# A change to a kernel

A Trainium2 kernel in Tile. Each change is traced through the code before it is run; then its result is given, and at the end why.

## The inputs

From the reference program:

~~~python
D_MODEL = 2048
BATCH = 1
SEQ = 256
DEPTH = 1
CHUNK = 64
N_MEM = 256
HG_WIDTH = D_MODEL // 2
HG_KDIM = 128
HG_HEADS = HG_WIDTH // HG_KDIM
HG_VDIM = HG_WIDTH // HG_HEADS
LRU_WIDTH = D_MODEL // 2
LRU_BLOCKS = 8
LRU_BLOCK = LRU_WIDTH // LRU_BLOCKS
CONV_WIDTH = 4
LRU_C = 8.0
XA_HEADS = 4
XA_HEAD_DIM = D_MODEL // XA_HEADS
D_FF = 256 * ((8 * D_MODEL // 3 + 255) // 256)
N_BRANCH = 2
IN_COLS = 4 * HG_WIDTH + 2 * LRU_WIDTH + N_BRANCH * D_MODEL
EPS = 1e-6
kernel_name = 'hybrid_hgrn2_rglru_gated_merge_macaron'
~~~

The reference program's inputs, by name, type and shape:

~~~text
x: float32 [1, 256, 2048]
mem: float32 [1, 256, 2048]
ffn1_norm: float32 [1, 2048]
ffn1_w_up: float32 [1, 2048, 11264]
ffn1_w_down: float32 [1, 5632, 2048]
mix_norm: float32 [1, 2048]
w_in: float32 [1, 2048, 10240]
b_gate: float32 [1, 2, 2048]
hgrn_lb_logits: float32 [2, 1024]
hgrn_norm: float32 [1, 1024]
conv_w: float32 [1, 4, 1024]
conv_b: float32 [1, 1024]
lru_wa: float32 [1, 8, 128, 128]
lru_ba: float32 [1, 1024]
lru_wx: float32 [1, 8, 128, 128]
lru_bx: float32 [1, 1024]
lru_lambda: float32 [1, 1024]
w_branch_a: float32 [1, 1024, 2048]
w_branch_b: float32 [1, 1024, 2048]
w_out: float32 [1, 2048, 2048]
xattn_norm: float32 [1, 2048]
mem_norm: float32 [1, 2048]
xattn_wq: float32 [1, 2048, 2048]
xattn_wkv: float32 [1, 2048, 4096]
xattn_wo: float32 [1, 2048, 2048]
ffn2_norm: float32 [1, 2048]
ffn2_w_up: float32 [1, 2048, 11264]
ffn2_w_down: float32 [1, 5632, 2048]
final_norm: float32 [2048]
~~~

## The kernel

This version passes the check below. Parts that the changes do not touch are left out, as marked.

~~~python
from contextlib import ExitStack, contextmanager
from itertools import count
import concourse.bass as bass
import concourse.tile as tile
from concourse import mybir
from concourse._compat import with_exitstack
F32 = mybir.dt.float32
F32R = mybir.dt.float32r
ACT = mybir.ActivationFunctionType
ALU = mybir.AluOpType
P = 128
T = 256
D = 2048
KT = D // P
DFF = 5632
FT = DFF // P
NG = DFF // 512
EPS = 1e-6
HEADS = 4
HD = D // HEADS
LEVELS = [1, 2, 4, 8, 16, 32, 64]
BACC = {"dynamic_dma_scratch_size": 1024}
VEC = {}
_at = 0
for _name, _n in [
    ("ffn1_norm", 16), ("mix_norm", 16), ("xattn_norm", 16), ("mem_norm", 16),
    ("ffn2_norm", 16), ("hgrn_norm", 8), ("lb0", 8), ("lb1", 8), ("lam", 8), ("conv_w", 32),
    ("conv_b", 8), ("ba", 8), ("bx", 8),
    ("ident", P), ("masks", 32 + 16 * 5),
]:
    VEC[_name] = (_at, _n)
    _at += _n
NVEC = _at
PAD = 16
FIRST = [
    "p0 p1 p2 p3 p4 p5 p6 p7",
    "m0 f1 m2 f3 f5 m4 f7 m6",
    "m0 f1 m2 f3 f5 m4 f7 m6",
    "f1 f3 M0 f4 f2 M6 f5 f7",
    "f1 a3 f0 a4 f2 a5 a6 f7",
    "f1 a3 f0 a4 f2 a5 a6 f7",
    "f1 a3 f0 a4 f2 a5 a6 f7",
    "f1 a3 f0 a4 f2 a5 a6 f7",
    "f1 a3 f0 a4 f2 a5 a6 f7",
    "f1 a3 f0 a4 f2 a5 a6 f7",
    "f1 a3 f0 a4 f2 a5 a6 f7",
]
KINDS = {"p": "plain", "m": "mixed", "M": "mixed", "f": "fast", "a": "fast"}
def first(g):
    return [(KINDS[e[0]], g, int(e[1])) for e in FIRST[g].split()]
def ffn_order(every=False):
    out = [("mixed" if p > 5 else "fast", 0, p) for p in range(8)] if every else first(0)
    down = [("down", 0, 1, c, 0) for c in range(4)]
    for g in range(1, NG):
        if every:
            out += [("fast", g, p) for p in (1, 3, 4, 0, 2, 5, 6, 7)]
        else:
            out += first(g)
        if g > 2 and g % 2:
            down = [("down", g - 2, 2, c, b) for c in range(4) for b in (g - 2, g - 1)]
        n = 2 if g < 3 else 4
        out, down = out + down[:n], down[n:]
    return out + [("down", NG - 2, 2, c, b) for c in range(4) for b in (NG - 2, NG - 1)]
def adds(name, e):
    return name == "ffn1" and e[0] == "fast" and f"a{e[2]}" in FIRST[e[1]]
def sums_ready(name, e):
    made = {0:(),1:(6,),2:(5,7),3:(5,7)}.get(e[1], (0, 5, 7) if e[1] % 2 else (0, 3, 5, 7))
    return name == "ffn2" and e[0] == "fast" and e[2] not in made
@with_exitstack
def block_kernel(ctx: ExitStack, tc: tile.TileContext, xT, xin, memT, vec, gfin, bgate, lruw, wu1, wd1, win, wv,
                 wg, wab, wout, wq, wk, wvm, wo, wu2, wd2, out_):
    nc = tc.nc
    pe, dve, act, sp = nc.tensor, nc.vector, nc.scalar, nc.sync
    def pool(name, bufs, **kw):
        return ctx.enter_context(tc.tile_pool(name=name, bufs=bufs, **kw))
# ... lines 76 to 85 left out
    def scope(**pools):
        with ExitStack() as inner:
            for name, bufs in pools.items():
                scoped[name] = inner.enter_context(tc.tile_pool(name=name, bufs=bufs, reuse_waits="tile"))
            yield
            for name in pools:
                del scoped[name]
    def slot(dt=F32, name="slot"):
        return slots.tile([P, 1024], dt, name=name, tag="slot")
    def t1(name="t1"):
        return scoped["tmp"].tile([P, T], F32, name=name, tag="t1")
    def bank(name="acc"):
        return psum.tile([P, 512], F32, name=name, tag="acc")
    vt = const.tile([P, NVEC], F32, name="vt")
    small_n = VEC["ident"][0]
    def col(name, i=0, n=1):
        a = VEC[name][0] + i
        return vt[:, a:a + n]
    ones = const.tile([P, P], F32, name="ones")
    dve.memset(ones, 1.0)
    warm = bank("warm")
    for _ in range(7):
        pe.matmul(warm[:, :P], ones, ones, start=True, stop=True)
    eps = const.tile([P, 1], F32, name="eps")
    ones_r = const.tile([P, P], F32R, name="onesr")
    xt = [const.tile([P, 4 * T], F32, name=f"x{q}") for q in range(4)]
    x = [xt[k // 4][:, (k % 4) * T:(k % 4 + 1) * T] for k in range(KT)]
    ident = col("ident", 0, P)
    done = {}
    def split(h, l, raw):
        done["high"] = act.activation(h, raw, ACT.Copy).ins
        done["low"] = dve.tensor_tensor(out=l, in0=raw, in1=h.bitcast(F32), op=ALU.subtract).ins
    def split_tiles():
        return hp.tile([P, 2048], F32R, name="h", tag="h"), lp.tile([P, 2048], F32R, name="l", tag="l")
    plan, ahead, made_ahead = [], [], []
    orders = {"ffn1": ffn_order(), "ffn2": ffn_order(every=True)}
    def plan_ffn(name, wu, wd):
        for e in orders[name]:
            src = wd[e[4], e[3]] if e[0] == "down" else wu[e[1], e[2]]
            kind = "fast" if e[0] == "fast" else "added" if name == "ffn1" and e[0] == "mixed" and f"M{e[2]}" in FIRST[e[1]] else "plain"
            if e[0] == "down" and 0 < e[4] < NG - 1 and e[4] % 2 == 0 and e[3] % 2:
                kind = "added"
            if adds(name, e):
                kind = "fast added"
            if name == "ffn2" and kind == "fast" and e[1] < 4:
                kind = "fast early"
            if sums_ready(name, e):
                kind = "ready"
                t = kept.tile([P, 2048], F32, name=f"t{e[1]}_{e[2]}")
                made_ahead.append((src, t))
                src = src, t
            plan.append(((name,) + e, src, kind))
    def plan_columns(name, w, which):
        plan.extend(((name, i), w[i], "plain") for i in which)
    def plan_rows(name, w, g):
        plan.extend(((name, g, kq), w[g, kq], "plain") for kq in range(w.shape[1]))
    plan_ffn("ffn1", wu1, wd1)
    first_middle = len(plan)
    for hf in range(2):
        for base in (8, 0):
# ... lines 146 to 156 left out
    for name, w in (("mv", wvm), ("o", wo)):
        for g in range(4):
            plan_rows(name, w, g)
    first_second = len(plan)
    plan_ffn("ffn2", wu2, wd2)
    head, rest = [], {}
    def make_ahead(src, to):
        t = scoped["prep"].tile([P, 2048], F32, name="prep", tag="prep")
        nc.gpsimd.dma_start(t, src)
        yield
        b = [t[:, i * 512:(i + 1) * 512] for i in range(4)]
        with tc.issue_after(done["low"]):
            for o, x, y in ((1, 0, 1), (0, 0, 2), (2, 2, 1), (3, 3, 2)):
                dve.tensor_tensor(out=b[o], in0=b[x], in1=b[y], op=ALU.subtract)
        nc.gpsimd.dma_start(to, t)
        yield
    under_way = []
    def beside(i):
        if under_way and (i >= under_way[0][0] or "prep" not in scoped):
            next(under_way.pop(0)[1])
        if made_ahead and "prep" in scoped and i >= turn[0] and i < first_second - 4:
            turn[0] = i + (3 + len(made_ahead) % 2 if "scores" in scoped else 3 if len(made_ahead) % 3 else 2)
            steps = make_ahead(*made_ahead.pop(0))
            next(steps)
            under_way.append((i + (2 if "scores" in scoped else 3), steps))
    turn = [first_middle + 2]
    planned = count()
    in_turn = ExitStack()
    def weights(*key):
        while plan and len(ahead) < 2:
            i = next(planned)
            k, src, kind = plan.pop(0)
            if i == 0:
                in_turn.enter_context(tc.manual_schedule(engines={sp.engine, act.engine, dve.engine}))
            if i == 0:
                begun.append(raw_tile())
                act.dma_start(begun[0][:, :512], in_blocks(src, 512)[:P])
            if i < len(head):
                head[i]()
            if plan and plan[0][2] == "added":
                begun.append(begin_added(plan[0][1]))
            ahead.append((k, prepare(src, kind, 4 if i < 4 else 1)))
            if i in rest:
                rest[i]()
            beside(i)
            if i == 7:
                in_turn.close()
        k, w = ahead.pop(0)
        assert k == key, (k, key)
        return w
    begun = []
    loads = count()
    def in_blocks(src, n):
        return src.rearrange("p (a n) -> (p a) n", n=n)
    def raw_tile():
        if "raw2" in scoped and next(loads) % 5 > 2:
            return scoped["raw2"].tile([P, 2048], F32, name="raw2", tag="raw2")
        if "raw1" in scoped and next(loads) % 4 == 3:
            return scoped["raw1"].tile([P, 2048], F32, name="raw1", tag="raw1")
        return rawp.tile([P, 2048], F32, name="raw", tag="raw")
    def begin_added(src):
        raw = raw_tile()
        l = lp.tile([P, 2048], F32R, name="l", tag="l")
        sp.dma_start(raw, src)
        act.activation(l, raw, ACT.Copy, scale=-1.0)
        nc.gpsimd.dma_start(l, src, accum_op=ALU.add)
        return raw, l
    def prepare(src, kind, cuts=1):
        if kind == "added":
            raw, l = begun.pop(0)
            h = hp.tile([P, 2048], F32R, name="h", tag="h")
            done["high"] = act.activation(h, raw, ACT.Copy).ins
            return h, l
        first = cuts > 1 and len(pairs1) == 1
        raw = begun.pop(0) if first else raw_tile()
        n = 2048 // cuts
        if kind == "plain":
            h, l = split_tiles()
            for a in range(0, 2048, n):
                if a or not first:
                    sp.dma_start(raw[:, a:a + n], in_blocks(src, n)[a // n * P:][:P] if cuts > 1 else src)
                if first and not a:
                    dve.tensor_scalar(out=h[:, :n], in0=raw[:, :n], scalar1=1.0, scalar2=None, op0=ALU.mult)
                    remainder(0)
                    done["low"] = dve.tensor_tensor(out=l[:, :n], in0=raw[:, :n], in1=h[:, :n].bitcast(F32),
                                                    op=ALU.subtract).ins
                else:
                    split(h[:, a:a + n], l[:, a:a + n], raw[:, a:a + n])
                if first and a == n:
                    sp.dma_start(opening[0][:, 272:], block(272, 256))
                    rounded(1)
                    remainder(1)
            return h, l
        if kind == "ready":
            src, t = src
            sp.dma_start(raw[:, 512:], src[:, 512:])
            td = raw_tile()
            sp.dma_start(td, t)
        else:
            sp.dma_start(raw, src)
            early = kind == "fast early"
            if early:
                td = slot(name="td")
            elif "raw2" in scoped:
                td = raw_tile()
            else:
                td = scoped["wide"].tile([P, 2048], F32, name="td", tag="wide")
            third, fourth = (raw[:, :512], raw[:, 512:1024]) if early else (td[:, 1024:1536], td[:, 1536:])
            two = [v[:, a:a + 1024].rearrange("p (i n) -> p i n", i=2) for v, a in ((td, 0), (raw, 512))]
            dve.tensor_tensor(out=two[0], in0=raw[:, None, :512].broadcast_to([P, 2, 512]), in1=two[1],
                              op=ALU.subtract)
            dve.tensor_tensor(out=third, in0=raw[:, 1024:1536], in1=td[:, :512], op=ALU.subtract)
            if not early:
                dve.tensor_tensor(out=fourth, in0=raw[:, 1536:], in1=third, op=ALU.subtract)
        h, l = split_tiles()
        if kind != "fast added":
            split(h[:, 512:], l[:, 512:], raw[:, 512:])
        else:
            act.activation(l[:, 512:], raw[:, 512:], ACT.Copy, scale=-1.0)
            nc.gpsimd.dma_start(l[:, 512:], src[:, 512:], accum_op=ALU.add)
            done["high"] = act.activation(h[:, 512:], raw[:, 512:], ACT.Copy).ins
        halves = [td[:, a:a + 1024] for a in ((0,) if kind == "fast early" else (0, 1024))]
        if kind == "fast early":
            dve.tensor_tensor(out=fourth, in0=raw[:, 1536:], in1=third, op=ALU.subtract)
            halves.append(raw[:, :1024])
        th = hp.tile([P, 2048], F32R, name="h", tag="h")
        if "wide" in scoped:
            tl = scoped["wide"].tile([P, 2048], F32R, name="tl", tag="wide")
        else:
            tl = lp.tile([P, 2048], F32R, name="tl", tag="l")
        for a, t in zip((0, 1024), halves):
            split(th[:, a:a + 1024], tl[:, a:a + 1024], t)
        return (h, l), (th, tl)
    def product(xs, *ws, late=()):
        accs = [bank() for _ in ws]
        def part(acc, w, ks):
            h, l = w
            for k in ks:
                pe.matmul(acc, h[:, k * P:(k + 1) * P], xs[k], start=k == 0, stop=False)
            flush(late)
            for k in ks:
                done["product"] = pe.matmul(acc[:, :T], l[:, k * P:(k + 1) * P], xs[k][:, :T], start=False,
                                            stop=k == KT - 1).ins
        parts = [range(KT)] if len(ws) == 1 else [range(KT - 4), range(KT - 4, KT)]
        for ks in parts:
            for acc, w in zip(accs, ws):
                part(acc, w, ks)
        return accs
    def two_ahead(xs, name, i, at, late=()):
        if i == at:
            both = product(xs, weights(name, i), weights(name, i + 1), late=late)
            two_ahead.next = both[1]
            return both[0]
        return two_ahead.next if i == at + 1 else product(xs, weights(name, i))[0]
    def rows_product(accs, xs, w, k0, first, last):
        terms = [(xs[k0 + j], t, j) for j in range(4) for t in range(2)]
        h, l = ([v[:, j * 512:(j + 1) * 512] for j in range(4)] for v in w)
        for x, t, j in terms:
            pe.matmul(accs[t], x[:, t * P:][:, :P], h[j], start=first and j == 0, stop=False)
            pe.matmul(accs[t], x[:, T + t * P:][:, :P], h[j], start=False, stop=False)
        for x, t, j in terms:
            done["product"] = pe.matmul(accs[t], x[:, t * P:][:, :P], l[j], start=False, stop=last and j == 3).ins
    def flush(late):
        while late:
            late.pop(0)()
    def summed(acc, out=None, by=None):
        lo = t1("lo")
        act.activation(lo, acc[:, T:], ACT.Copy)
        out = t1("sum") if out is None else out
        dve.tensor_tensor(out=out, in0=acc[:, :T], in1=lo, op=ALU.add)
        if by is not None:
            dve.tensor_tensor(out=out, in0=out, in1=by, op=ALU.mult)
        return out
    class Operands:
        def __init__(self):
            self.tiles = []
            self.cur = None
        def new(self):
            if len(self.tiles) % 2 == 0:
                self.cur = slot(F32R, "ops")
            t = self.cur[:, (len(self.tiles) % 2) * 512:][:, :512]
            self.tiles.append(t)
            return t
        def add(self, src, gain=None):
            t = self.new()
            if gain is None:
                act.activation(t[:, :T], src, ACT.Copy)
                dve.tensor_tensor(out=t[:, T:], in0=src, in1=t[:, :T].bitcast(F32), op=ALU.subtract)
            else:
                act.activation(t[:, :T], src, ACT.Copy, scale=gain)
                dve.scalar_tensor_tensor(out=t[:, T:], in0=src, scalar=gain, in1=t[:, :T].bitcast(F32),
                                         op0=ALU.mult, op1=ALU.subtract)
            return t
        def add_two(self, acc):
            a = self.new()
            self.new()
            ov = self.cur.rearrange("p (z s c) -> p z s c", z=2, s=2)
            av = acc.rearrange("p (z c) -> p z c", z=2)
            act.activation(ov[:, :, 0], av, ACT.Copy)
            dve.tensor_tensor(out=ov[:, :, 1], in0=av, in1=ov[:, :, 0].bitcast(F32), op=ALU.subtract)
    class Squares:
        def __init__(self):
            self.ss = None
        def add(self, src):
            if self.ss is None:
                self.ss = scoped["norms"].tile([P, T], F32, name="ss", tag="ss", bufs=1)
                act.activation(self.ss, src, ACT.Square)
            else:
                s = t1("sq")
                act.activation(s, src, ACT.Square)
                dve.tensor_tensor(out=self.ss, in0=self.ss, in1=s, op=ALU.add)
        def rstd(self):
            acc = bank()
            pe.matmul(acc[:, :T], ones, self.ss, start=True, stop=True)
            std = t1("std")
            act.activation(std, acc[:, :T], ACT.Sqrt, bias=eps, scale=1.0 / D)
            r = scoped["norms"].tile([P, T], F32, name="rstd", tag="rstd")
            dve.reciprocal(out=r, in_=std)
            return r
        def rstd_tokens(self):
            acc = bank()
            for t in range(2):
                pe.matmul(acc[:, t:t + 1], self.ss[:, t * P:(t + 1) * P], ones[:, :1], start=True, stop=True)
            std = small.tile([P, 2], F32, name="stdt", tag="stdt")
            act.activation(std, acc[:, :2], ACT.Sqrt, bias=eps, scale=1.0 / D)
            r = small.tile([P, 2], F32, name="rtok", tag="rtok")
            dve.reciprocal(out=r, in_=std)
            return r
    FFN1_POOLS = dict(wide=3, hd=1, xd=2, raw1=1)
    FFN2_POOLS = dict(wide=2, raw2=2, hid=1, hd=1)
    class TokenSquares:
        def __init__(self):
            self.ss = small.tile([P, 8 + PAD], F32, name="sst", tag="sst")[:, :8]
        def add(self, c, ts=range(2), by_vector=False):
            for t in ts:
                name = "hd" if "hd" in scoped else "tmp2"
                junk = scoped[name].tile([P, 512], F32, name="junk", tag=name)
                x, o = xt[c][:, t * 512:(t + 1) * 512], self.ss[:, t * 4 + c:t * 4 + c + 1]
                if by_vector:
                    dve.tensor_tensor(out=junk, in0=x, in1=x, op=ALU.mult)
                    dve.tensor_reduce(out=o, in_=junk, axis=mybir.AxisListType.X, op=ALU.add)
                else:
                    act.activation(junk, x, ACT.Square, accum_out=o)
        def rstd_tokens(self, ts=range(2)):
            std = small.tile([P, 2], F32, name="stdt", tag="stdt")
            r = small.tile([P, 2], F32, name="rtok", tag="rtok")
            a, n = ts[0], len(ts)
            s, q = std[:, a:a + n], r[:, a:a + n]
            dve.tensor_reduce(out=s, in_=self.ss[:, 4 * a:4 * (a + n)].rearrange("p (t c) -> p t c", t=n),
                              axis=mybir.AxisListType.X, op=ALU.add)
            act.activation(s, s, ACT.Sqrt, bias=eps, scale=1.0 / D)
            dve.reciprocal(out=q, in_=s)
            return r
    def root_ready(x):
        root = small.tile([P, 1], F32, name="root", tag="root")
        act.activation(root, x[:, :1], ACT.Abs)
        act.activation(root, root, ACT.Sqrt)
    def by_feature(r):
        diag = t1("diag")
        for t in range(2):
            dve.tensor_scalar(out=diag[:, t * P:(t + 1) * P], in0=ident, scalar1=r[:, t:t + 1], scalar2=None,
                              op0=ALU.mult)
        acc = bank()
        pe.matmul(acc[:, :T], ones, diag, start=True, stop=True)
        o = scoped["norms"].tile([P, T], F32, name="rstd", tag="rstd")
        act.activation(o, acc[:, :T], ACT.Copy)
        return o
    def turned(tile, which=range(2)):
        accs = [bank() for _ in which]
        for y, acc in zip(which, accs):
            for z in range(2):
                for t in range(2):
                    pe.transpose(acc[:, z * T + t * P:][:, :P], tile[:, t * 512 + (2 * y + z) * P:][:, :P], ident)
        return accs
    def normed(ops, c, gain):
        accs = turned(xt[c])
        for m in range(4):
            ops.add(accs[m // 2][:, m % 2 * T:][:, :T], col(gain, 4 * c + m))
    BOTH = [0, 2, 4, 6]
    xd = []
    def scaled(g, a, gain, k):
        for z in range(2):
            act.activation(g[:, z * T:][:, :T], a[:, z * T:(z + 1) * T], ACT.Copy, scale=gain(k + z))
    def operand_pairs(src, gain, q, xg, out, every=False, made=None):
        for a in src:
            i = len(out)
            g = xg[:, i * 512:(i + 1) * 512]
            if made:
# ... lines 445 to 448 left out
                split(h[:, :512], l[:, :512], g)
            less = None if i else (h[:, 512:768], l[:, 512:768])
            if every:
                less = None
                if q == 3:
                    if not i:
                        xd.append(slot(F32R, "xd"))
                    less = [xd[-1][:, a:a + 256] for a in (512 * i, 512 * i + 256)]
            elif 2 * q + i in BOTH:
                n = 512 * (BOTH.index(2 * q + i) % 2)
                if not n:
                    xd.append(scoped["xd"].tile([P, 1024], F32R, name="xd", tag="xd"))
                less = [xd[-1][:, a:a + 256] for a in (n, n + 256)]
            out.append(((h, l), less))
        def sums(which=((0, "less"), (0, "sums"), (1, "less"), (1, "sums"))):
            s = slot(name="xs")
            for i, ((h, l), less) in enumerate(out):
                a = [xg[:, i * 512 + j * P:][:, :P] for j in range(4)]
                def made(h, l, n, at, terms):
                    o = [s[:, at + j * P:][:, :P] for j in range(n)]
                    for j, (x, y, op) in enumerate(terms(o)):
                        dve.tensor_tensor(out=o[j], in0=x, in1=y, op=op)
                    split(h, l, s[:, at:at + n * P])
                if less and (i, "less") in which:
                    made(*less, 2, 0, lambda o: ((a[0], a[1], ALU.subtract), (a[2], a[3], ALU.subtract)))
                if (every or i or 2 * q in BOTH) and (i, "sums") in which:
                    if not every and not i and len(which) > 1:
                        s = slot(name="xs")
                    made(h[:, 512:], l[:, 512:], 4, 512 * i,
                         lambda o: ((a[1], a[3], ALU.add), (o[0], a[0], ALU.subtract),
                                    (a[1], a[0], ALU.subtract), (a[2], o[1], ALU.subtract)))
        return sums
    held = []
    def three(products, last=0, hold=False, early=0):
        high = [(acc, ah, bh, start) for acc, (ah, al), (bh, bl), start, _ in products]
        low = [(acc, al, bh, False) for acc, (ah, al), (bh, bl), _, _ in products]
        if early:
            for i in range(0, len(high), 2):
                for acc, a, b, start in high[i:i + 2] + low[i:i + 2]:
                    pe.matmul(acc, a, b, start=start, stop=False)
                if i < early:
                    for acc, (ah, _), (_, bl), _, _ in products[i:i + 2]:
                        pe.matmul(acc, ah, bl, start=False, stop=False)
            high, low, products = [], [], products[early:]
        for acc, a, b, start in [m for pair in zip(high, low) for m in pair]:
            pe.matmul(acc, a, b, start=start, stop=False)
        for acc, (ah, al), (bh, bl), _, stop in held + products[last:] + ([] if hold else products[:last]):
            pe.matmul(acc, ah, bl, start=False, stop=stop)
        held[:] = products[:last] if hold else []
    def part(pair, i, n):
        return [v[:, i * n:(i + 1) * n] for v in pair]
    PRODUCTS = {
        "fast": [(0, 1, 0), (2, 3, 1), (7, 2, 2), (4, 4, 3), (6, 5, 4), (5, 6, 5), (3, 7, 6)],
        "ready": [(0, 1, 0), (2, 3, 1), (7, 2, 2), (4, 5, 3), (6, 4, 4), (5, 6, 5), (3, 7, 6)],
        "mixed": [(0, 1, 1), (2, 3, 1), (1, 1, 6), (3, 3, 6), (1, 0, 3), (3, 2, 3), (-1, 0, 2), (-2, 2, 2)],
        "plain": [(0, 0, 1), (1, 0, 2), (0, 1, 0), (1, 1, 3), (2, 2, 1), (3, 2, 2), (2, 3, 0), (3, 3, 3)],
    }
    def ffn(name, pairs, sq, then, begin=(), sums=()):
        order = orders[name]
        uses = {}
        for e in order:
            if e[0] != "down":
                for i, (_, _, n) in enumerate(PRODUCTS[e[0]]):
                    uses.setdefault((e[1], n), []).append((e[2], i))
        hids, accs = {}, {}
        late = []
        rstd = None
        def activate(sg, gate, up, t):
            act.activation(sg, gate, ACT.Silu, scale=rstd[:, t:t + 1])
            dve.scalar_tensor_tensor(out=sg, in0=up, scalar=rstd[:, t:t + 1], in1=sg, op0=ALU.mult, op1=ALU.mult)
        def turn(g, hid):
            for y in range(2):
                acc = bank()
                for z in range(2):
                    for t in range(2):
                        pe.transpose(acc[:, z * T + t * P:][:, :P], hid[t][:, (2 * y + z) * P:][:, :P], ident)
                o = slot(F32R, "hidop")
                ov = o.rearrange("p (z s c) -> p z s c", z=2, s=2)
                av = acc.rearrange("p (z c) -> p z c", z=2)
                act.activation(ov[:, :, 0], av, ACT.Copy)
                dve.tensor_tensor(out=ov[:, :, 1], in0=av, in1=ov[:, :, 0].bitcast(F32), op=ALU.subtract)
                hids[2 * g + y] = o
        def tick():
            for i in range(len(late)):
                n, f = late.pop(0)
                if n > 1:
                    late.append((n - 1, f))
                else:
                    f()
        for at, e in enumerate(order):
            w = weights(name, *e)
            kind = e[0]
            following = order[at + 1][0] if at + 1 < len(order) else None
            if kind != "down":
                g, p = e[1:]
                fast = kind == "fast"
                products = []
                for i, (a, b, n) in enumerate(PRODUCTS["ready" if sums_ready(name, e) else kind]):
                    u = uses[g, n]
                    if u[0] == (p, i):
                        accs[n] = bank()
                    own, less = pairs[p]
                    products.append((accs[n], part(own, a, P) if a >= 0 else part(less, -1 - a, P), part(w[b // 4] if fast else w, b % 4, 512),
                                     u[0] == (p, i), u[-1] == (p, i)))
                three(products, 3 if adds(name, e) else 0, adds(name, e) and p == 6,
                      4 if at == 0 and name == "ffn1" else 0)
                last = at + 1 == len(order) or order[at + 1][1] != g or following == "down"
                ends = kind != "plain" and uses[g, 0][-1][0] == p
                if ends or last:
                    if ends or kind == "plain":
                        if "hid" in scoped:
                            ev = [scoped[n].tile([P, 1024], F32, name=n, tag=n) for n in ("hid", "hd")]
                            e0, e3, e1, e2 = (v[:, i:i + 512] for v in ev for i in (0, 512))
                        else:
                            ev = scoped["wide"].tile([P, 2048], F32, name="ev", tag="wide")
                            e0, e1, e2, e3 = (ev[:, i * 512:(i + 1) * 512] for i in range(4))
                        if rstd is None:
                            with tc.issue_after(done["high"]):
                                rstd = sq.rstd_tokens()
                if ends:
                    act.activation(e0, accs[0], ACT.Copy)
                    dve.tensor_tensor(out=e1, in0=accs[5], in1=e0, op=ALU.add)
                    dve.tensor_tensor(out=e2, in0=accs[4], in1=e1, op=ALU.add)
                if last:
                    if kind == "plain":
                        activate(e0, accs[0], accs[1], 0)
                        activate(e3, accs[3], accs[2], 1)
                    else:
                        for o, n, x in ((e0, 1, e0), (e1, 3, e1), (e1, 2, e1)):
                            dve.tensor_tensor(out=o, in0=accs[n], in1=x, op=ALU.add)
                        activate(e0, e0, e1, 0)
                        for o, n, x in ((e3, 6, e2), (e2, 3, e2)):
                            dve.tensor_tensor(out=o, in0=accs[n], in1=x, op=ALU.add)
                        activate(e3, e3, e2, 1)
                    late.append((4 if g else 2, lambda g=g, hid=(e0, e3): turn(g, hid)))
            else:
                first, n, c, block = e[1:]
                if block == first:
                    accs["down"] = [bank(), bank()]
                for t in range(2):
                    products = []
                    for k in range(4):
                        a = hids[2 * block + k // 2][:, k % 2 * 512:][:, :512]
                        products.append((accs["down"][t], (a[:, t * P:][:, :P], a[:, T + t * P:][:, :P]),
                                         part(w, k, 512), block == first and k == 0, block == first + n - 1 and k == 3))
                    three(products)
                    if block == first + n - 1:
                        o = xt[c][:, t * 512:(t + 1) * 512]
                        done["residual"] = dve.scalar_tensor_tensor(out=o, in0=accs["down"][t], scalar=0.5, in1=o,
                                                                    op0=ALU.mult, op1=ALU.add).ins
                        if block == NG - 1:
                            then(c, t)
# ... lines 601 to 607 left out
    def gain1(k):
        return opening[0][:, k:k + 1]
    def block(a, n):
        return xT[a * P:(a + n) * P].rearrange("(p n) -> p n", p=P)
    def rounded(z):
        act.activation(opening[1][:, z * T:][:, :T], opening[0][:, 16 + z * T:][:, :T], ACT.Copy, scale=gain1(z))
    def remainder(z):
        dve.scalar_tensor_tensor(out=opening[2][:, z * T:][:, :T], in0=opening[0][:, 16 + z * T:][:, :T],
                                 scalar=gain1(z), in1=opening[1][:, z * T:][:, :T].bitcast(F32), op0=ALU.mult,
                                 op1=ALU.subtract)
# ... lines 618 to 639 left out
        sums = operand_pairs([src[:, a:a + 512]], gain1, q, xg, out)
# ... lines 641 to 643 left out
    def head_residual(i):
        for c in (2 * i, 2 * i + 1):
            for t in range(2):
                sp.dma_start(xt[c][:, t * 512:(t + 1) * 512], xin[t * P:(t + 1) * P, c * 512:(c + 1) * 512])
            sq1.add(c, by_vector=c == 3)
        if i:
            sp.dma_start(vt[:, small_n:NVEC], vec[:, small_n:])
    head += [lambda p=p: head_x(p) for p in range(8)]
    def early_sums():
        scaled(xq[0][1], opening[0][:, 16:], gain1, 0)
        for which in ((1, "sums"), (0, "less")):
            sums1[0]((which,))
    after = {}
    for i, at in enumerate((6, 6)):
        after.setdefault(at, []).append(lambda i=i: head_residual(i))
    after.setdefault(3, []).append(early_sums)
    for q, at in ((1, 7), (2, 8), (3, 9)):
        after.setdefault(at, []).append(lambda q=q: sums1[q](((0, "less"), (1, "sums"))))
    rest.update((at, lambda fs=fs: [f() for f in fs]) for at, fs in after.items())
    def late_sums(q):
        with tc.issue_after(done["low"]):
            sums1[q](((0, "sums"),))
    for q, i in ((1, 16), (2, 17), (3, 26)):
        rest[i] = lambda q=q: late_sums(q)
    def first_sums():
        (h, l), _ = pairs1[0]
        s = slot(name="xs")
        a, o = ([s[:, n + j * P:][:, :P] for j in range(4)] for n in (0, 512))
        with tc.issue_after(done["low"]):
            dve.tensor_tensor(out=s[:, :512], in0=h[:, :512].bitcast(F32), in1=l[:, :512].bitcast(F32), op=ALU.add)
            for j, (x, y, op) in enumerate(((a[1], a[3], ALU.add), (o[0], a[0], ALU.subtract),
                                            (a[1], a[0], ALU.subtract), (a[2], o[1], ALU.subtract))):
                dve.tensor_tensor(out=o[j], in0=x, in1=y, op=op)
            split(h[:, 512:], l[:, 512:], s[:, 512:])
    rest[33] = first_sums
    par = const.tile([P, 96], F32, name="par")
    lb, oml, c8, nc8 = (par[:, i * 8:(i + 1) * 8] for i in range(4))
    w = [par[:, 32 + i * 8:40 + i * 8] for i in range(8)]
    def parameters():
# ... lines 683 to 686 left out
        act.activation(w[1], w[1], ACT.Exp)
        last = act.activation(w[2], w[2], ACT.Exp).ins
        dve.tensor_tensor(out=w[2], in0=w[1], in1=w[2], op=ALU.add)
        dve.reciprocal(out=w[2], in_=w[2])
        dve.tensor_tensor(out=lb, in0=w[1], in1=w[2], op=ALU.mult)
        dve.tensor_scalar(out=oml, in0=lb, scalar1=-1.0, scalar2=1.0, op0=ALU.mult, op1=ALU.add)
        with tc.issue_after(last):
            act.activation(w[3], lam, ACT.Abs)
            act.activation(w[3], w[3], ACT.Exp, scale=-1.0)
# ... lines 696 to 710 left out
    def to_mix(c, t):
# ... lines 712 to 714 left out
        if c == 0:
            with tc.issue_after(done["residual"]):
                parameters()
        if c == 2:
# ... lines 719 to 723 left out
    with scope(**FFN1_POOLS):
        ffn("ffn1", pairs1, sq1, to_mix)
    middle = ExitStack()
    middle.enter_context(scope(tmp=6, tmp2=1, norms=2))
    parts = middle.enter_context(ExitStack())
    parts.enter_context(scope(scores=1, extra=2, prep=2))
    xs = xs2.tiles
    side = []
    def pump(n):
        while n > 0 and side:
            try:
                with tc.issue_after(done["product"]):
                    n -= n if next(side[0]) else 1
            except StopIteration:
                side.pop(0)
    def heads(t):
        return t.rearrange("p (h t) -> p h t", h=4)
    Q, F, G, XB, GB = ({} for _ in range(5))
    v = [scoped["extra"].tile([P, 1024], F32, name=f"v{t}", tag="extra") for t in range(2)]
    rs = {}
    def proj(i):
        acc = two_ahead(xs, "in", i, 8, late2)
        if not rs:
            rs["t"] = sq2.rstd_tokens()
            rs["f"] = by_feature(rs["t"])
        return acc
    def unit_silu(to, base, i):
        hf, h = divmod(i, 4)
        if h == 0:
            to[hf] = slot(name="silu")
        s = summed(proj(base + i), by=rs["f"])
        o = heads(to[hf])[:, h]
        act.activation(o, s, ACT.Sigmoid)
        dve.tensor_tensor(out=o, in0=o, in1=s, op=ALU.mult)
    def unit_f(i):
        hf, h = divmod(i, 4)
        if h == 0:
            F[hf] = slot(name="f")
        s = summed(proj(8 + i), by=rs["f"])
        o = heads(F[hf])[:, h]
        act.activation(s, s, ACT.Sigmoid)
        dve.tensor_scalar(out=o, in0=s, scalar1=oml[:, i:i + 1], scalar2=lb[:, i:i + 1], op0=ALU.mult, op1=ALU.add)
    def unit_plain(to, base, i):
        hf, h = divmod(i, 4)
        if h == 0:
            to[hf] = slot(name="plain")
        summed(proj(base + i), out=heads(to[hf])[:, h], by=rs["f"])
    vacc = {}
    def unit_v(g, kq):
        if kq == 0:
            vacc[g] = [bank(), bank()]
        rows_product(vacc[g], xs, weights("v", g, kq), 4 * kq, kq == 0, kq == 3)
        if kq == 3:
            for t in range(2):
                act.activation(v[t][:, g * 512:(g + 1) * 512], vacc[g][t], ACT.Copy, scale=rs["t"][:, t:t + 1])
# ... lines 779 to 785 left out
        accs = vacc["gate", g]
# ... lines 787 to 793 left out
    Y = {}
    S = scoped["scores"].tile([P, 3 * 512], F32, name="S", tag="S")
    dve.memset(S[:, :1024], 0.0)
    def hgrn(hf):
# ... lines 798 to 804 left out
        def within(n, out):
            acc, wide = bank(), 16 if n else 32
            for i in range(8):
                for b in range(4):
                    at = i // 4 * P + b * 32
                    r = qv[:, i % 4, at:at + 32]
                    if n:
                        r = r.rearrange("p (j two n) -> p j two n", two=2, n=n)[:, :, 1]
                    pe.matmul(acc[b * 32:(b + 1) * 32, i * wide:(i + 1) * wide], kv[:, i % 4, at:at + 32], r,
                              start=True, stop=True)
            m = col("masks", 32 + 16 * (n.bit_length() - 1), 16) if n else col("masks", 0, 32)
# ... lines 816 to 822 left out
        tots = slot(name="tots")
        tot, at = f, 0
        for n in LEVELS:
            if n >= 32:
                acc = bank()
                for g in range(2):
                    for h in range(4):
                        i = g * 4 + h
                        for a in range(0, P, 2 * n):
                            s = g * P + a
                            pe.matmul(acc[a:a + n, i * n:(i + 1) * n], kv[:, h, s:s + n], qv[:, h, s + n:s + 2 * n],
                                      start=True, stop=True)
                for a in range(0, P, 2 * n):
# ... lines 836 to 854 left out
            if n < 64:
                new = tots[:, at:at + 512 // n]
                at += 512 // n
                dve.tensor_tensor(out=new, in0=pairs[:, :, 0], in1=pairs[:, :, 1], op=ALU.mult)
                tot = new
        acc = bank()
        for h in range(4):
            pe.matmul(acc[:, h * P:(h + 1) * P], kv[:, h, :P], qv[:, h, P:], start=True, stop=True)
        act.activation(S[:, 1024:], acc, ACT.Copy)
        yield True
        y = Y["a", hf] = slot(name="ya")
        for pair in range(2):
            os, squares = [], []
            for z in range(2):
                h = pair * 2 + z
                c = (hf * 4 + h) * P
                o = bank()
                pe.matmul(o[:, :T], v[0][:, c:c + P], Sv[:, ::2, h, :], start=True, stop=False)
                pe.matmul(o[:, P:T], v[1][:, c:c + P], Sv[:, 1, h, :], start=False, stop=True)
                os.append(o)
                s, h = t1("osq"), scoped["tmp"].tile([P, T], F32R, name="osqh", tag="t1")
                act.activation(s, o[:, :T], ACT.Square)
                act.activation(h, s, ACT.Copy)
                l = scoped["tmp"].tile([P, T], F32R, name="osql", tag="t1")
                dve.tensor_tensor(out=l, in0=s, in1=h.bitcast(F32), op=ALU.subtract)
                squares.append((h, l))
            yield True
            ss = bank()
            for z in range(2):
                for i, s in enumerate(squares[z]):
                    pe.matmul(ss[:, z * T:(z + 1) * T], ones_r, s, start=i == 0, stop=i == 1)
            std = scoped["tmp2"].tile([P, 512], F32, name="ostd", tag="part")
            act.activation(std, ss, ACT.Sqrt, bias=eps, scale=1.0 / P)
# ... lines 888 to 897 left out
    def room():
        while under_way:
            next(under_way.pop(0)[1])
        parts.close()
        parts.enter_context(scope(prep=3))
        return
        yield
    def lru(hf):
# ... lines 906 to 918 left out
        for to, wi, bias in ((r, 0, "ba"), (i, 4, "bx")):
            for n in range(4):
                if n % 2 == 0:
                    acc = bank()
                pe.matmul(acc[:, n % 2 * T:][:, :T], lw[:, (wi + n) * P:(wi + n + 1) * P], heads(xc)[:, n],
                          start=True, stop=True)
                for m in (n - 1, n) if n % 2 else ():
# ... lines 926 to 966 left out
    def branch_a():
        for h in range(8):
            ys.add(heads(Y["a", h // 4])[:, h % 4])
            yield
    for u in units:
        if not u():
            pump(2)
    pump(1 << 30)
    for h in range(8):
        ys.add(heads(Y["b", h // 4])[:, h % 4])
    merged = Operands()
    late = []
    def merge(c, accs):
        m = slot(name="merge")
        for t in range(2):
            o = m[:, t * 512:(t + 1) * 512]
            g = [gates[2 * c + b][:, t * 512:(t + 1) * 512] for b in range(2)]
            dve.tensor_tensor(out=o, in0=accs[0][t], in1=g[0], op=ALU.mult)
            dve.tensor_tensor(out=g[1], in0=accs[1][t], in1=g[1], op=ALU.mult)
            dve.tensor_tensor(out=o, in0=o, in1=g[1], op=ALU.add)
        def turn():
            for acc in turned(m):
                merged.add_two(acc)
        late.append(turn)
    accs = []
    for g in range(8):
        accs.append([bank(), bank()])
        for kq in range(2):
            rows_product(accs[-1], ys.tiles[8 * (g % 2):], weights("ab", g, kq), 4 * kq, kq == 0, kq == 1)
            flush(late)
        if g % 2:
            merge(g // 2, accs)
            accs = []
    def to_residual(c, accs):
        for t in range(2):
            o = xt[c][:, t * 512:(t + 1) * 512]
            dve.tensor_tensor(out=o, in0=accs[t], in1=o, op=ALU.add)
    xs3, sq3 = Operands(), TokenSquares()
    for c in range(4):
        accs = [bank(), bank()]
        for kq in range(4):
            rows_product(accs, merged.tiles, weights("out", c, kq), 4 * kq, kq == 0, kq == 3)
            flush(late)
        to_residual(c, accs)
        if c == 2:
            root_ready(xt[c])
        sq3.add(c)
        late.append(lambda c=c: normed(xs3, c, "xattn_norm"))
    qs = Operands()
    ms, sqm = Operands(), Squares()
    for m in range(KT):
        acc = two_ahead(xs3.tiles, "q", m, 0, late)
        if m == 0:
            rtok = sq3.rstd_tokens()
            dve.tensor_scalar(out=rtok, in0=rtok, scalar1=HD ** -0.5, scalar2=None, op0=ALU.mult)
        qs.add(summed(acc))
        for i in range(2 * m, 2 * m + 2) if m < 4 else (m + 4,) if m < 12 else ():
            if i % 4 == 0:
                mt = slot(name="mem")
                sp.dma_start(mt, memT[:, i * T:(i + 4) * T])
            mk = heads(mt)[:, i % 4]
            ms.add(mk, col("mem_norm", i))
            sqm.add(mk)
    ks = Operands()
    for m in range(KT):
        acc = two_ahead(ms.tiles, "k", m, 0)
        if m == 0:
            rmem, rmtok = sqm.rstd(), sqm.rstd_tokens()
        ks.add(summed(acc))
    probs = {}
    def scores(h):
        p = slot(name="p")
        pv = p.rearrange("p (t m) -> p t m", t=4)
        for t in range(2):
            acc = bank()
            for j in range(4):
                d = h * 4 + j
                a, b = t * P, T + t * P
                pe.matmul(acc, qs.tiles[d][:, a:a + P], ks.tiles[d], start=(j == 0), stop=False)
                pe.matmul(acc[:, :T], qs.tiles[d][:, b:b + P], ks.tiles[d][:, :T], start=False, stop=(j == 3))
            s = summed(acc, out=pv[:, t], by=rmem)
            st = small.tile([P, 4], F32, name="st", tag="st", bufs=4)
# ... lines 1049 to 1054 left out
            yield
        acc = bank()
        for mt in range(2):
            for t in range(2):
                pe.transpose(acc[:, mt * T + t * P:][:, :P], pv[:, t, mt * P:(mt + 1) * P], ident)
        ps = slot(F32R, "ps")
        psv = ps.rearrange("p (m t) -> p m t", m=2)
# ... lines 1062 to 1068 left out
    for g in range(4):
        accs = [bank(), bank()]
        for kq in range(4):
            rows_product(accs, ms.tiles, weights("mv", g, kq), 4 * kq, kq == 0, kq == 3)
            pump(1)
        for t in range(2):
            s = slot(F32R, "vs")
            f = scoped["tmp2"].tile([P, 512], F32, name="vf", tag="part")
# ... lines 1077 to 1082 left out
    for h in range(HEADS):
        for j in range(4):
            acc = bank()
            for t in range(2):
                ps = probs[h][:, t * 512:(t + 1) * 512]
                s = vs[h, t]
                pe.matmul(acc, s[:, j * P:(j + 1) * P], ps, start=(t == 0), stop=False)
                pe.matmul(acc[:, :T], s[:, 512 + j * P:512 + (j + 1) * P], ps[:, :T], start=False, stop=(t == 1))
            os.add(summed(acc))
    pairs2, sums2, sq4 = [], [], TokenSquares()
    def gain2(k):
        return col("ffn2_norm", k)
    def to_ffn(c):
        out = []
        sums2.append(operand_pairs(turned(xt[c]), gain2, c, slot(name="xg"), out, every=True))
        pairs2.extend(out)
        if c < 2:
            sums2.pop(0)()
    out3 = []
    def to_ffn_half(y):
        if not y:
            out3.append(slot(name="xg"))
            out3.append([])
        sums = operand_pairs(turned(xt[3], [y]), gain2, 3, *out3, every=True)
        pairs2.append(out3[1][-1])
        if y:
            sums2.extend(lambda n=n: sums(((0, n), (1, n))) for n in ("less", "sums"))
    for c in range(4):
        accs = [bank(), bank()]
        for kq in range(4):
            rows_product(accs, os.tiles, weights("o", c, kq), 4 * kq, kq == 0, kq == 3)
# ... lines 1114 to 1117 left out
    middle.close()
    assert not made_ahead and not under_way
    sq5 = TokenSquares()
    gains, more, put_off = [], {}, []
    def to_out(c, t):
# ... lines 1123 to 1127 left out
        if c == 2:
            b = more.setdefault(t, small.tile([P, PAD], F32, name=f"more{t}", tag=f"more{t}")[:, :2])
# ... lines 1130 to 1132 left out
        if c < 3:
            dve.tensor_tensor(out=y[c], in0=y[c], in1=g, op=ALU.mult)
        if c == 2 and t:
            root_ready(y[c])
        if c == 3:
            st = small.tile([P, 2], F32, name="stdt", tag="stdt")
# ... lines 1139 to 1143 left out
            if t:
                with tc.issue_after(done["residual"]):
                    flush(put_off)
            def scale(i, o):
                if i > 1:
                    dve.tensor_scalar(out=o, in0=o, scalar1=r, scalar2=None, op0=ALU.mult)
                else:
                    act.activation(o, o, ACT.Copy, scale=r)
                sp.dma_start(out_[t * P:(t + 1) * P, i * 512:(i + 1) * 512], o)
# ... lines 1153 to 1157 left out
    with scope(**FFN2_POOLS):
        ffn("ffn2", pairs2, sq4, to_out, late, sums2)
def _layout(inputs):
    import numpy as np
    a = {k: np.asarray(v) for k, v in inputs.items()}
    def columns(w):
        k, m = w.shape
        return np.ascontiguousarray(w.reshape(k // P, P, m // P, P).transpose(2, 1, 0, 3)).reshape(m // P, P, k)
    def rows(w):
        m = w.shape[1]
        w = w.reshape(-1, 4, P, m // 512, 512).transpose(3, 0, 2, 1, 4)
        return np.ascontiguousarray(w).reshape(m // 512, -1, P, 2048)
    def up(w):
        w = w.reshape(8, 2, P, 2, NG, 512)[:, :, :, ::-1]
        return np.ascontiguousarray(w.transpose(4, 0, 2, 1, 3, 5)).reshape(NG, 8, P, 2048)
    def down(w):
        w = w.reshape(NG, 4, P, 4, 512)
        return np.ascontiguousarray(w.transpose(0, 3, 2, 1, 4)).reshape(NG, 4, P, 2048)
    def by_turns(u, v):
        return np.ascontiguousarray(np.stack([t.reshape(-1, 4, 512) for t in (u, v)], axis=2)).reshape(-1, 2 * D)
    def features(t):
        return np.ascontiguousarray(t[0].T.reshape(KT, P, T).transpose(1, 0, 2)).reshape(P, KT * T)
    def first(gain, t):
        t = features(t)
        blocks = [np.concatenate([vector(gain), t[:, :T]], axis=1), t[:, T:512]]
        blocks += [t[:, i:i + 512] for i in range(512, KT * T, 512)]
        return np.concatenate([b.reshape(-1) for b in blocks])
    def in_quarters(t):
        t[0, :4] = t[0, :4].reshape(4, P, 4, 512).transpose(0, 2, 1, 3).reshape(4, P, 2048)
        return t
    def vector(t):
        return t.reshape(-1, P).T
    vec = np.zeros((P, NVEC), np.float32)
    def put(name, t):
        at, n = VEC[name]
        vec[:, at:at + n] = t
    for name in ("ffn1_norm", "mix_norm", "xattn_norm", "mem_norm", "ffn2_norm", "hgrn_norm", "conv_w", "conv_b"):
        put(name, vector(a[name][0]))
# ... lines 1196 to 1223 left out
def kernel(**inputs):
# ... lines 1225 to 1229 left out
    args = [
        nc.dram_tensor(n, t.shape, mybir.dt.from_np(t.dtype), kind="ExternalInput").ap() for n, t in arrays.items()
    ]
    args.append(nc.dram_tensor("out", (T, D), F32, kind="ExternalOutput").ap())
# ... lines 1234 to 1237 left out
def unlayout(o):
    return o.reshape(1, T, D)
~~~

## The check

Each version is built for the chip and then run in the instruction-level simulator with its race detector on. The run must end, and the outputs must be finite and agree with the reference within bounds. A version can fail by a data race, a semaphore race, a deadlock, NaN or inf, wrong values, a read of memory that it has not written, or a refusal by the build. The simulator fills memory that was never written with NaN and refuses most reads of bytes that still belong to an earlier tile. Tile gives a tile its slot at its first write; tiles of one tag take their slots in the order in which the code first writes them, while other ready work may be reordered; a deadlock over slots is found when the kernel is built. The race detector takes semaphore waits and drains, with what follows from them, as order. Queue order serves between TensorE's matmuls and transposes, except in the row-tile case below; on another engine it does not order a compute instruction's write after an earlier compute instruction's read, whatever the distance. It also counts as data races, when nothing orders them, two engines on one PSUM bank and 32-partition quadrant, reads included; two matmuls from different row tiles of one tiling mode into one bank and quadrant; and two Pool instructions in which different Q7 cores both read or both write the same 16 partitions, the cores being counted from each operand's start partition. A wait on an engine's compute instruction covers its earlier compute instructions. Most reads of SBUF or PSUM bytes last written under another tensor's name are refused, padding included.

## Change 1, to the kernel above

~~~diff
--- before.py
+++ after.py
@@ -18,6 +18,7 @@
 EPS = 1e-6
 HEADS = 4
 HD = D // HEADS
+HALVES = (5, 6, 7)
 LEVELS = [1, 2, 4, 8, 16, 32, 64]
 BACC = {"dynamic_dma_scratch_size": 1024}
 VEC = {}
@@ -479,7 +480,7 @@
                                     (a[1], a[0], ALU.subtract), (a[2], o[1], ALU.subtract)))
         return sums
     held = []
-    def three(products, last=0, hold=False, early=0):
+    def three(products, last=0, hold=False, early=0, tiled=False):
         high = [(acc, ah, bh, start) for acc, (ah, al), (bh, bl), start, _ in products]
         low = [(acc, al, bh, False) for acc, (ah, al), (bh, bl), _, _ in products]
         if early:
@@ -490,6 +491,16 @@
                     for acc, (ah, _), (_, bl), _, _ in products[i:i + 2]:
                         pe.matmul(acc, ah, bl, start=False, stop=False)
             high, low, products = [], [], products[early:]
+        if tiled:
+            steps = high + low
+            steps += [(acc, ah, bl, False) for acc, (ah, _), (_, bl), _, _ in products]
+            stops = [False] * (2 * len(high)) + [p[4] for p in products]
+            for n in range(len(steps) + 2):
+                for at, r in ((n, 0), (n - 2, 64)):
+                    if 0 <= at < len(steps):
+                        acc, a, b, start = steps[at]
+                        pe.matmul(acc, a[r:r + 64], b[r:r + 64], start=start and not r, stop=stops[at] and r > 0)
+            return
         for acc, a, b, start in [m for pair in zip(high, low) for m in pair]:
             pe.matmul(acc, a, b, start=start, stop=False)
         for acc, (ah, al), (bh, bl), _, stop in held + products[last:] + ([] if hold else products[:last]):
@@ -551,7 +562,8 @@
                     products.append((accs[n], part(own, a, P) if a >= 0 else part(less, -1 - a, P), part(w[b // 4] if fast else w, b % 4, 512),
                                      u[0] == (p, i), u[-1] == (p, i)))
                 three(products, 3 if adds(name, e) else 0, adds(name, e) and p == 6,
-                      4 if at == 0 and name == "ffn1" else 0)
+                      4 if at == 0 and name == "ffn1" else 0,
+                      name == "ffn2" and kind == "fast" and g in HALVES)
                 last = at + 1 == len(order) or order[at + 1][1] != g or following == "down"
                 ends = kind != "plain" and uses[g, 0][-1][0] == p
                 if ends or last:
~~~

### Trace

1. The diff, hunk by hunk.
- Hunk 1 adds `HALVES = (5, 6, 7)`, a set of group indices g.
- Hunk 2 gives `three` a flag `tiled=False`.
- Hunk 3 adds the `tiled` branch: each matmul is cut into two K=64 matmuls, on partitions 0:64 and 64:128 of `a` and `b`, both into the same PSUM `acc` (tag "acc"). The second half trails by two steps. The branch returns before the `held` code.
- Hunk 4 sets `tiled` for ffn2, kind "fast", g in 5, 6, 7.

2. Which pieces take the branch? `orders["ffn2"] = ffn_order(every=True)` gives `("fast", g, p) for p in (1, 3, 4, 0, 2, 5, 6, 7)` for g ≥ 1. NG = 5632 / 512 = 11, so groups 5, 6 and 7 exist: 24 calls. `adds` needs `name == "ffn1"`, so `last` = 0 and `hold` = False. `early` is 0 for ffn2, so `high`, `low` and `products` are whole. Could the early `return` lose held matmuls? `held[:] = products[:last] if hold else []` leaves the list empty after every non-holding call, and every ffn2 call before g = 5 is non-holding. Nothing is pending, and nothing should be set.

3. The steps list. "fast" and "ready" each have 7 products, with accumulators n = 0..6 in order. `steps` has 21 entries: 0–6 are high (ah·bh), 7–13 low (al·bh), 14–20 (ah·bl). Step s writes `accs[s % 7]`. `stops` is 14 False values plus `p[4]` for 7 products, also 21 long. The loop runs n = 0..22. The r = 0 half covers at = 0..20 at n = 0..20, and the r = 64 half covers at = 0..20 at n = 2..22. Every half is issued exactly once.

4. Are the operands legal? `a = part(own, a, P)` is a [128, 128] F32R slice and `b = part(w[b // 4], b % 4, 512)` is a [128, 512] F32R slice, both starting at partition 0. `a[r:r + 64]` and `b[r:r + 64]` both start at partition r. The Trainium skill, "TensorE: Matmul & The Clock Gate", states that the row position of a tile comes from where the two operands start in SBUF, at 0/32/64/96. Here 0 and 64 match for both operands. The output is the full [128, 512] fp32 bank, which respects N ≤ 512. Whether float32r is restricted under row tiling, the Trainium skill does not say, so the printed lines give no ground for a refusal. The bytes read are subsets of those the untiled form read, written by `split` under the same names.

5. Accumulation flags. `uses[g, n]` lists (p, i) in order, so `u[0]` is p = 1 and `u[-1]` is p = 7. At g = 5, p = 1, each `accs[n] = bank()` is fresh and `start` is True in `high`.
- For accumulator 0, step 0 with r = 0 has `start and not r` True. It clears the written bits of the bank on all four quadrants and overwrites.
- Step 0 with r = 64 comes later in issue, with start False, and adds.
- Steps 7 and 14 add in both halves.
- At p = 7, step 14 with r = 64 carries `stop`, and it is the last write to that bank.

Each bank holds one group and gets one start, which is its first write in issue order. The sum over K = 0..63 plus K = 64..127 equals the K = 128 product. Executed in issue order, the values would agree up to rounding.

6. PSUM slots. Seven banks are first written in the order 0..6 at n = 0..6, the same order as `zip(high, low)` gave. No `bank()` call is added or moved, and the readers after `ends` and `last` still follow the complete call. The demand for slots is unchanged. The pool sizes (lines 76 to 85) are left out.

7. The issue order on TensorE for g = 5, p = 1, written as (row tile, bank):
- n = 0: (0, acc0)
- n = 1: (0, acc1)
- n = 2: (0, acc2), (64, acc0)
- n = 3: (0, acc3), (64, acc1)
- n = 7: (0, acc0) step 7, (64, acc5)
- n = 9: (0, acc2), (64, acc0) step 7
- n = 22: (64, acc6) step 20

Neighbouring matmuls never share a bank: within one n the banks differ by 2 mod 7, and from (64, n−2) to (0, n+1) they differ by 3. Still, acc0 is written by row tile 0 at n = 0 and by row tile 64 at n = 2. Both have M = 128, so both cover quadrants 0–3 of one bank, and both are in the same 64-row tiling mode.

8. What orders (0, acc0) at n = 0 before (64, acc0) at n = 2? Between them lie only two matmuls on the same queue, (0, acc1) and (0, acc2).
- The Trainium skill, "PSUM — Partial Sum Buffer", states that different row tiles must not access one bank at the same time and that software has to synchronise them. It adds that two such writes into one bank and quadrant raised the collision error when measured.
- Tile gives two TensorE instructions queue order only. The check takes queue order between TensorE instructions except across row tiles, and it counts this very pair as a race with no allowance for distance.
- The branch adds no drain and no wait on a TensorE instruction.

Could an operand wait supply the order? The n = 2 matmul may wait for ScalarE's write of `h` or for the release of a bank. Those writes come from `split` in `prepare` and depend on DMA loads and on earlier pieces' readers, not on the n = 0 matmul of this call. No other engine reads acc0 until p = 7, so no chain runs from the first write through another engine back to the second. The pair is unordered.

9. Is the stagger enough on later steps? At n = 7 row tile 0 writes acc0 again after row tile 64 did at n = 2, and row tile 64 follows at n = 9. Every bank alternates between the two row tiles six times per call, across 24 calls. Spacing lowers the chance of overlap in time but creates no semaphore order. Waits on the `bl` tiles at steps 14–20 come from the VectorE subtract of `split`, which also does not follow these matmuls.

10. Weighing. Values, flags, slots and space hold by steps 2–6. A refusal of K = 64 float32r operands at partition 64 has no support in the printed lines. The cross-row-tile write into one bank and quadrant is present on every schedule, first at ffn2, g = 5, p = 1, between steps (0, r = 0) and (0, r = 64) into `accs[0]`. The forecast is that the build succeeds and the race detector reports a PSUM data race there.

Verdict before the run: it fails with a data race (chance of passing: 6 in 100).

### Result

The version failed with a data race.

~~~text
PsumBankConflict: PSUM bank conflict (core 0): PE WRITE(acc_16187) and the earlier PE WRITE(acc_16187) both use PSUM bank 0, partitions 0-31, and nothing orders them: the earlier instruction is PE instruction #9792 and engine PE is only synchronized with PE instructions through #9731. PSUM collision: two Tensor Engine matmuls from different row tiles (stationary operands at SBUF partitions 0 and 64, tiling mode 64x128) write the same PSUM bank quadrant (partitions 0-127 and 0-127) without ordering. The PE array runs different row tiles of one tiling mode concurrently; on trn2 this is NRT error 1004 (PSUM_COLLISION) at 4 or more fp32 columns per matmul and silently wrong sums at 1-2 columns.
Prior Instruction I-16194 :  PE Matmult wait:S[Activation_49]>=1201 out=[dt.float32@acc_16187_set:[[512, 128], [1, 512]]] in=[dt.float32r@h_16137_set+512:[[2048, 64], [1, 512]], dt.float32r@xh_13669_set:[[1024, 64], [1, 128]]] start_tensor_calc=True stop_tensor_calc=False tile_size=(64, 128) tile_position=(0, 0) 
Current Instruction I-16197 :  PE Matmult out=[dt.float32@acc_16187_set:[[512, 128], [1, 512]]] in=[dt.float32r@h_16137_set+131584:[[2048, 64], [1, 512]], dt.float32r@xh_13669_set+65536:[[1024, 64], [1, 128]]] start_tensor_calc=False stop_tensor_calc=False tile_size=(64, 128) tile_position=(64, 0) 
~~~

## Trying a fix

Steps 7 and 8 found it: the message's pair I-16194 and I-16197 is the first product's two halves into `acc_16187`, tile positions (0, 0) and (64, 0). The second has no wait, and PE is synchronized only through #9731, before #9792. A repair must give each bank one row tile at a time, with any handover behind a wait or an explicit drain.

~~~diff
--- before.py
+++ after.py
@@ -481,4 +481,5 @@
         return sums
     held = []
+    row_turns = count()
     def three(products, last=0, hold=False, early=0, tiled=False):
         high = [(acc, ah, bh, start) for acc, (ah, al), (bh, bl), start, _ in products]
@@ -495,10 +496,16 @@
             steps = high + low
             steps += [(acc, ah, bl, False) for acc, (ah, _), (_, bl), _, _ in products]
-            stops = [False] * (2 * len(high)) + [p[4] for p in products]
-            for n in range(len(steps) + 2):
-                for at, r in ((n, 0), (n - 2, 64)):
-                    if 0 <= at < len(steps):
-                        acc, a, b, start = steps[at]
-                        pe.matmul(acc, a[r:r + 64], b[r:r + 64], start=start and not r, stop=stops[at] and r > 0)
+            turn, prev, n = next(row_turns), None, len(products)
+            for phase in range(2):
+                for at in reversed(range(len(steps))) if phase else range(len(steps)):
+                    acc, a, b, start = steps[at]
+                    r = 64 * ((at % n + turn + phase) % 2)
+                    with ExitStack() as behind:
+                        if prev is not None:
+                            behind.enter_context(tc.issue_after(prev))
+                        prev = pe.matmul(acc, a[r:r + 64], b[r:r + 64], start=start and not phase,
+                                         stop=phase == 1 and at < n and products[at][4]).ins
+                if not phase:
+                    act.activation(b[:, :1], b[:, :1].bitcast(F32), ACT.Copy)
             return
         for acc, a, b, start in [m for pair in zip(high, low) for m in pair]:
~~~

Even and odd banks use opposite row tiles and swap once per call. Between phases ScalarE rewrites one already rounded column: it waits for the last first-phase matmul, and the reversed second phase starts by reading it. `issue_after` keeps the order, and `row_turns` starts the next call on the same row tile per bank. Slots are unchanged. The risks are the in-place F32R copy, the issue edges and how the detector carries the ScalarE wait; they look moderate. Chance of passing: 80 in 100.

The patched version passed the check.

The run confirms that the patched order satisfies the race detector and that build, slots and values hold; it was not run on a chip. The patch cures the fault: while a bank holds one accumulator, it changes row tile only behind a ScalarE write that waits for TensorE. It gives up the two-step lag and any overlap across the handover, and the `issue_after` chain also fixes the issue order between banks. Whether that chain is needed was not tested alone.

## Why change 1 failed

The check and the Trainium skill, "PSUM — Partial Sum Buffer", decide the case: different row tiles must not use one bank at once, and software must synchronise them. Queue order protected these lines before the change because the untiled matmuls use no row tiles.

A chip is exposed too: message and skill agree on error 1004 at four or more fp32 columns, and these matmuls write 512. Whether the two-step lag avoids overlap there was not run.

The trace in hindsight. Step 8 decided it, and it holds, with step 9 on why the lag supplies no order. Step 9's count is loose: each bank takes six half writes per call, which is five changes of row tile inside the call, and one more where the next call starts on the same bank. The first run reached the race, so the build had accepted the K = 64 float32r operands at partition 64 that step 4 weighed, and had found no slot deadlock, for which step 6 lacked the pool sizes. The values of the version in step 5 were not compared, since the race ended its check. The patched version's values agree, with the same half products added in another order.

To carry over. When a change splits a matmul's contraction into row tiles at different SBUF start partitions, check that no two row tiles of one tiling mode write one PSUM bank and quadrant, for which a bank of its own for each row tile is the simple form, with the partial sums added afterwards, or that the bank passes from one row tile to the other only behind a semaphore wait or a drain. Staggering the halves on the TensorE queue does not order two row tiles that write one bank and quadrant.
